# A change to a kernel

A Trainium2 kernel in Tile. Each change is traced through the code before it is run; then its result is given, and at the end why.

## The inputs

From the reference program:

~~~python
D_MODEL = 1024
BATCH = 1
SEQ = 512
DEPTH = 2
GROUP_WIDTH = D_MODEL // 4
MIX_WIDTH = 4 * GROUP_WIDTH
FOX_HEADS = 4
FOX_HEAD_DIM = GROUP_WIDTH // FOX_HEADS
Q_BLOCK = 128
GLA_HEADS = 4
GLA_DV = GROUP_WIDTH // GLA_HEADS
GLA_DK = GLA_DV // 2
GLA_GATE_RANK = 16
GLA_GATE_TAU = 16.0
GLA_CHUNK = 64
MLA_HEADS = 4
MLA_NOPE_DIM = 64
MLA_ROPE_DIM = 32
MLA_V_DIM = GROUP_WIDTH // MLA_HEADS
MLA_Q_LORA = 256
MLA_KV_LORA = 128
ROPE_THETA = 10000.0
SSM_D_INNER = GROUP_WIDTH
SSM_HEAD_DIM = 64
SSM_HEADS = SSM_D_INNER // SSM_HEAD_DIM
SSM_GROUPS = 2
SSM_STATE = 128
SSM_CONV = 4
SSM_CHUNK = 128
SSM_CONV_DIM = SSM_D_INNER + 2 * SSM_GROUPS * SSM_STATE
FFN_HIDDEN = -(-8 * D_MODEL // (3 * 256)) * 256
EPS = 1e-6
IN_COLS = sum(IN_SPLITS)
kernel_name = "hybrid_fox_gla_mla_ssd_block"
~~~

The reference program's inputs, by name, type and shape:

~~~text
x: float32 [1, 512, 1024]
positions: int32 [1, 512]
norm1: float32 [2, 1024]
w_in: float32 [2, 1024, 3000]
fox_f_bias: float32 [2, 4]
gla_gate_w2: float32 [2, 16, 128]
gla_gate_b: float32 [2, 128]
gla_out_norm: float32 [2, 64]
mla_q_norm: float32 [2, 256]
mla_w_uq: float32 [2, 256, 384]
mla_kv_norm: float32 [2, 128]
mla_w_ukv: float32 [2, 128, 512]
ssm_conv_w: float32 [2, 4, 768]
ssm_conv_b: float32 [2, 768]
ssm_dt_bias: float32 [2, 4]
ssm_A_log: float32 [2, 4]
ssm_D: float32 [2, 4]
ssm_norm: float32 [2, 256]
w_out: float32 [2, 1024, 1024]
norm2: float32 [2, 1024]
w_gate: float32 [2, 1024, 2816]
w_up: float32 [2, 1024, 2816]
w_down: float32 [2, 2816, 1024]
final_norm: float32 [1024]
~~~

## The kernel

This version passes the check below. Parts that the changes do not touch are left out, as marked.

~~~python
import numpy as np
import concourse.bass as bass
import concourse.tile as tile
from concourse import mybir
AF = mybir.ActivationFunctionType
ALU = mybir.AluOpType
F32 = mybir.dt.float32
F32R = mybir.dt.float32r
I32 = mybir.dt.int32
PSUM = bass.MemoryType.PSUM
P = 128
T = 512
NB = T // P
D = 1024
KC = D // P
HID = 2816
HC = HID // P
EPS = 1e-6
FQ, FK, FV, FF = 0, 256, 512, 768
GQ, GK, GV, GR, GG = 772, 900, 1028, 1284, 1540
MCQ, MCKV, MKR = 1556, 1812, 1940
SZ, SXBC, SDT = 1972, 2228, 2996
NEG = -1.0e30
TAU = 16.0
AHEAD = 2
# ... lines 26 to 32 stand in the diff
    return False
def _rope_inv():
    return np.float32(10000.0) ** (-(np.arange(16, dtype=np.float32) / np.float32(16.0)))
def _consts():
    c = np.zeros((P, 2), np.float32)
    d = np.arange(P) % 32
    c[:, 0] = _rope_inv()[d % 16]
    c[:, 1] = np.where(d < 16, -1.0, 1.0)
    return c
# ... lines 42 to 50 left out
def trunk(tc, I, out, depth=2, dbg=None):
    nc = tc.nc
    PE, V, S, G = nc.tensor, nc.vector, nc.scalar, nc.gpsimd
    def blk(i, n=P):
        return slice(i * n, (i + 1) * n)
    from contextlib import ExitStack
    with ExitStack() as es:
        pool = lambda name, bufs=1, **k: es.enter_context(tc.tile_pool(name=name, bufs=bufs, **k))
        cp = pool("const")
        xp = pool("resid")
        ap = pool("act", bufs=8)
        wp = pool("weights", bufs=3)
        sp = pool("small", bufs=1)
        mp = pool("mix", bufs=1)
        pj = pool("psum_proj", bufs=2, space=PSUM)
        pm = pool("psum_mix", bufs=4, space=PSUM)
        pa = pool("psum_acc", bufs=2, space=PSUM)
        def ps_proj(name):
            return pj.tile([P, T], F32, tag="pj", name=name)
        def ps_mix(name):
# ... lines 71 to 78 stand in the diff
        ident = cp.tile([P, P], F32, name="ident")
        G.affine_select(ident, ones, pattern=[[-1, P]], compare_op=ALU.is_equal, fill=0.0, base=0,
                        channel_multiplier=1)
# ... lines 82 to 88 stand in the diff
                        channel_multiplier=-1)
        maskA = cp.tile([P, T], F32, name="maskA")
        V.memset(maskA, 0.0)
        G.affine_select(maskA[:, 384:512], zeros, pattern=[[-1, P]], compare_op=ALU.is_ge, fill=-NEG, base=0,
                        channel_multiplier=1)
        ones_h = cp.tile([P, P], F32, name="ones_h")
        V.memset(ones_h, 0.0)
        V.memset(ones_h[0:64, 0:64], 1.0)
        V.memset(ones_h[64:128, 64:128], 1.0)
        bdiag = cp.tile([P, P], F32, name="bdiag")
        V.memset(bdiag, 0.0)
        for h in range(4):
            V.memset(bdiag[32 * h:32 * h + 32, blk(h % 2, 64)], 1.0)
        gmask = cp.tile([P, 4, 64], I32, name="gmask")
        for half in range(2):
            V.tensor_copy(gmask[64 * half:64 * half + 64],
                          tri[64 * half:64 * half + 64, 64 * half:64 * half + 64].unsqueeze(1).broadcast_to((64, 4, 64)))
        restart = cp.tile([P, 8, 64], F32, name="restart")
        V.memset(restart, 1.0)
        V.memset(restart[:, :, 0:1], 0.0)
        sel = cp.tile([40, 4, P], F32R, name="sel")
        for h in range(4):
            V.tensor_tensor(sel[:, h, :], ident[0:40, 4 + h:5 + h].broadcast_to((40, P)),
                            ident[0:40, 36 + h:37 + h].broadcast_to((40, P)), op=ALU.add)
        S.preload_act_table_set(ACT_SET)
        xb = []
# ... lines 115 to 124 stand in the diff
        nc.scalar.dma_start(prow[32:80, :], I["ssm_conv_w"].rearrange("l t (k p) -> (l t k) p", p=P))
        nc.scalar.dma_start(prow[80:92, :], I["ssm_conv_b"].rearrange("l (k p) -> (l k) p", p=P))
        nc.scalar.dma_start(prow[92:94, :], I["gla_gate_b"])
        nc.scalar.dma_start(prow[94:98, :], I["mla_q_norm"].rearrange("l (k p) -> (l k) p", p=P))
        nc.scalar.dma_start(prow[98:100, :], I["mla_kv_norm"])
        nc.scalar.dma_start(prow[100:104, :], I["ssm_norm"].rearrange("l (k p) -> (l k) p", p=P))
        nc.scalar.dma_start(prow[104:112, :], I["final_norm"].rearrange("(k p) -> k p", p=P))
        for half in range(2):
            nc.scalar.dma_start(prow[112:114, blk(half, 64)], I["gla_out_norm"])
        bc = cp.tile([P, 2, 16], F32, name="bc")
        for i, nm in enumerate(("fox_f_bias", "ssm_dt_bias", "ssm_A_log", "ssm_D")):
# ... lines 136 to 142 stand in the diff
        pps = ps_mix("pps")
        PE.transpose(pps[:, 0:P], prow, ident)
        pc = cp.tile([P, P], F32, name="pc")
        V.tensor_copy(pc, pps[:, 0:P])
        col = lambda i: pc[:, i:i + 1]
        dcol = cp.tile([P, 2, 2], F32, name="dcol")
        for c in range(2):
            for hh in range(2):
                V.tensor_copy(dcol[blk(hh, 64), :, c:c + 1],
                              bc[blk(hh, 64), :, 12 + 2 * c + hh:13 + 2 * c + hh])
        gsgn = cp.tile([P, 8], F32, name="gsgn")
        V.memset(gsgn[:, 0:4], -1.0)
        V.memset(gsgn[:, 4:8], 1.0)
        gbias = cp.tile([P, 2, 8], F32, name="gbias")
        gfac = cp.tile([P, 2, 8], F32, name="gfac")
        V.tensor_tensor(gbias, bc[:, :, 0:8], gsgn.unsqueeze(1).broadcast_to((P, 2, 8)), op=ALU.mult)
        V.memset(gfac, -1.0)
        S.activation(gfac[:, :, 4:8], bc[:, :, 8:12], AF.Exp)
# ... lines 161 to 167 stand in the diff
            V.tensor_scalar(kk, kk, -12582912.0, None, op0=ALU.add)
            for c in _pieces():
                V.scalar_tensor_tensor(ang, kk, -c, ang, op0=ALU.mult, op1=ALU.add)
            pi = float(np.nextafter(np.float32(np.pi), np.float32(0)))
            V.tensor_scalar(ang, ang, pi, -pi, op0=ALU.min, op1=ALU.max)
            V.scalar_tensor_tensor(ab, ang, -1.0, ang, op0=ALU.mult, op1=ALU.max)
            V.tensor_scalar(ab, ab, -1.0, float(np.pi / 2), op0=ALU.mult, op1=ALU.add)
            S.activation(cs[64:96], ab[64:96], AF.Sin)
            S.activation(cs[96:128], ang[96:128], AF.Sin)
            V.tensor_scalar(cs[96:128], cs[96:128], rc[96:128, 1:2], None, op0=ALU.mult)
            V.memset(cs[0:64], 1.0)
        class Weights:
            def __init__(self):
                self.queue, self.ready, self.n = [], [], 0
            def add(self, load, nk, ncol, pack=None):
                self.queue.append((load, nk, ncol, pack))
            def fetch(self):
# ... lines 185 to 187 left out
                raw = wp.tile([P, 1024], F32, tag="wr", name=f"wr{i}")
                load(raw[:, :n].rearrange("p (k c) -> p k c", k=nk), raw)
                h = wp.tile([P, 1024], F32R, tag="wh", name=f"wh{i}")
                lo = wp.tile([P, 1024], F32R, tag="wl", name=f"wl{i}")
                if pack is None:
                    S.copy(h[:, :n], raw[:, :n])
                    E = G if on_pool(i) else V
                    E.tensor_tensor(lo[:, :n], raw[:, :n], h.bitcast(F32)[:, :n], op=ALU.subtract)
                else:
                    for dst, src in pack:
                        S.copy(dst(h), src(raw))
                        V.tensor_tensor(dst(lo), src(raw), dst(h.bitcast(F32)), op=ALU.subtract)
                    nk, ncol = pack_shape[nk, ncol]
                    n = nk * ncol
                self.ready.append(tuple(t[:, :n].rearrange("p (k c) -> p k c", k=nk) for t in (h, lo)))
# ... lines 203 to 208 left out
        def add_block(*srcs):
# ... lines 210 to 216 left out
            W.add(load, nk, srcs[0].shape[1])
        def add_small(l):
            def load(v, raw):
                G.memset(raw, 0.0)
                w = I["w_in"][l].rearrange("(k p) c -> p k c", p=P)
# ... lines 222 to 224 left out
            W.add(load, KC, P)
        def add_mla(l):
            v8 = lambda t, n: t[:, :8 * n].rearrange("p (k c) -> p k c", k=8)
            cut = lambda a, n, w: (lambda t: v8(t, w)[:, :, a:a + n])
            W.add(lambda v, raw: nc.sync.dma_start(v, I["mla_w_uq"][l].rearrange("(k p) c -> p k c", p=P)), 2, 384,
# ... lines 230 to 232 left out
            W.add(lambda v, raw: nc.sync.dma_start(raw[:, :512], I["mla_w_ukv"][l]), 1, 512,
                  [(dst(i), src(i)) for i in range(2)])
        def layer_weights(l):
            win, wout = I["w_in"][l], I["w_out"][l]
            cols = lambda c0: add_block(win[:, c0:c0 + P])
            add_small(l)
            for c0 in FRONT_COLS + (GQ, GK):
                cols(c0)
            tok = lambda c0: (add_block(win[0:512, c0:c0 + 256]), add_block(win[512:1024, c0:c0 + 256]))
            tok(GV)
            for c0 in (MCKV, MCQ, MCQ + P, FK, FQ):
                cols(c0)
            tok(FV)
            cols(FK + P)
            cols(FQ + P)
# ... lines 248 to 253 left out
            for j0, j1 in HID_PARTS:
                for j in range(j0, j1):
                    add_block(I["w_gate"][l][:, blk(j)])
                    add_block(I["w_up"][l][:, blk(j)])
                for m in range(KC):
                    add_block(I["w_down"][l, j0 * P:j1 * P, blk(m)])
        for l in range(depth):
            layer_weights(l)
        def prod(ps, w, act, c0=0):
            wh, wl = w
            n = len(act)
            for k, (ah, al) in enumerate(act):
                PE.matmul(ps, lhsT=wh[:, k, c0:c0 + P], rhs=ah, start=k == 0, stop=False)
                PE.matmul(ps, lhsT=wl[:, k, c0:c0 + P], rhs=ah, start=False, stop=False)
                PE.matmul(ps, lhsT=wh[:, k, c0:c0 + P], rhs=al, start=False, stop=k == n - 1)
        def prod_tok(ps, parts, b):
            n = len(parts)
            for k, ((ah, al), wh, wl) in enumerate(parts):
# ... lines 272 to 280 stand in the diff
            S.activation(t, r, AF.Square)
            V.scalar_tensor_tensor(v, t, -0.5, v, op0=ALU.mult, op1=ALU.mult)
            V.scalar_tensor_tensor(r, v, 1.5, r, op0=ALU.add, op1=ALU.mult)
            return r
        class Norm:
            def __init__(self, g0, name, final=False):
                self.g0, self.name, self.final, self.act = g0, name, final, []
            def chunk(self, k):
                name, g = self.name, col(self.g0 + k)
                ah = ap.tile([P, T], F32 if self.final else F32R, tag="ah", name=f"{name}h{k}")
                S.activation(ah, xT[k], AF.Copy, scale=g)
                if not self.final:
                    al = ap.tile([P, T], F32R, tag="al", name=f"{name}l{k}")
                    V.scalar_tensor_tensor(al, xT[k], g, ah.bitcast(F32), op0=ALU.mult, op1=ALU.subtract)
                    ah = (ah, al)
                self.act.append(ah)
                if k == 0:
# ... lines 298 to 311 stand in the diff
                PE.matmul(pr[:, b:b + 1], lhsT=r[0:1, blk(b)], rhs=onec[0:1], start=True, stop=True)
            c = sp.tile([P, 4], F32, tag="rcol", name=name)
# ... lines 314 to 320 stand in the diff
            S.copy(h, src)
            V.tensor_tensor(lo, src, h.bitcast(F32), op=ALU.subtract)
            return h, lo
        def joint_gates(l, sm, res):
            ps = ps_mix(f"jg{l}")
            for b in range(NB):
                PE.transpose(ps[:, 8 * b:8 * b + 8], sm[0:8, blk(b)], ident[0:8, 0:8])
            j = lambda nm: sp.tile([P, 4, 8], F32, tag=f"j{nm}", name=f"j{nm}{l}")
            f2 = lambda t: t.rearrange("p b c -> p (b c)")
            bcast = lambda t: t.unsqueeze(1).broadcast_to((P, 4, 8))
            y, e, s, s2, p, spl, a, csum, tot = (j(n) for n in ("y", "e", "s", "q", "p", "sp", "a", "cs", "tot"))
            V.tensor_tensor(y, ps[:, 0:32].rearrange("p (b c) -> p b c", b=4), bcast(gsgn), op=ALU.mult)
            V.tensor_tensor(y, y, bcast(gbias[:, l, :]), op=ALU.add)
            V.scalar_tensor_tensor(e, y, -1.0, y, op0=ALU.mult, op1=ALU.max)
            S.activation(e, e, AF.Exp, scale=-1.0)
            V.tensor_scalar(s, e, 2.0, None, op0=ALU.add)
# ... lines 337 to 340 left out
            for k in range(7, 0, -1):
                V.scalar_tensor_tensor(p, p, 2.0 / (2 * k + 1), s2, op0=ALU.add, op1=ALU.mult)
            V.scalar_tensor_tensor(p, p, 2.0, s, op0=ALU.add, op1=ALU.mult)
            V.scalar_tensor_tensor(spl, y, 0.0, p, op0=ALU.max, op1=ALU.add)
# ... lines 345 to 347 left out
            PE.matmul(pc_[:, 0:32], lhsT=tri, rhs=f2(a), start=True, stop=True)
            PE.matmul(pc_[:, 32:64], lhsT=ones, rhs=f2(a), start=True, stop=True)
            V.tensor_copy(f2(csum), pc_[:, 0:32])
            V.tensor_copy(f2(tot), pc_[:, 32:64])
            pre = sp.tile([P, 3, 4], F32, tag="jpre", name=f"jpre{l}")
            V.tensor_copy(pre[:, 0, :], tot[:, 0, 0:4])
            for b in (1, 2):
                V.tensor_tensor(pre[:, b, :], pre[:, b - 1, :], tot[:, b, 0:4], op=ALU.add)
            V.tensor_tensor(csum[:, 1:4, 0:4], csum[:, 1:4, 0:4], pre, op=ALU.add)
            yield
            pr = ps_mix(f"jr{l}")
            for b in range(NB):
                PE.transpose(pr[0:8, blk(b)], csum[:, b, :], ident)
            rows = sm[0:8]
            S.copy(rows, pr[0:8, :])
            rr = sp.tile([40, T], F32R, tag="jrr", name=f"jrr{l}")
# ... lines 364 to 366 left out
            ncs = sp.tile([P, 4, 4], F32, tag="jn", name=f"jn{l}")
            V.tensor_scalar(ncs, csum[:, :, 4:8], -1.0, None, op0=ALU.mult)
            dec = sp.tile([P, 4, 4], F32, tag="jd", name=f"jd{l}")
            V.tensor_tensor(dec, ncs, tot[:, :, 4:8], op=ALU.add)
            res.update(rows=rows, rr=rr, spl=spl, ncs=ncs, dec=dec, tot=tot)
        def ssm(l, fr, g_, res):
            rr, spl, ncs, dec, tot = (g_[n] for n in ("rr", "spl", "ncs", "dec", "tot"))
            z, xs, Bm, Cm = fr[0:2], fr[2:4], fr[4:6], fr[6:8]
            S.activation(dec, dec, AF.Exp)
# ... lines 376 to 382 stand in the diff
                for b in (b0, b0 + 1):
                    for c in range(2):
                        PE.transpose(ps[:, blk(2 * (b - b0) + c)], xs[c][:, blk(b)], ident)
                v4 = lambda t: t.rearrange("p (b h d) -> p b h d", b=2, h=4)
                bc4 = lambda t: t.unsqueeze(3).broadcast_to((P, 2, 4, 64))
                V.tensor_tensor(v4(xdt[b0 // 2]), v4(ps), bc4(spl[:, b0:b0 + 2, 4:8]), op=ALU.mult)
                V.tensor_tensor(v4(xdc[b0 // 2]), v4(ps), bc4(dec[:, b0:b0 + 2, :]), op=ALU.mult)
            yield
            for g in range(2):
                ps = ps_mix(f"bt{l}_{g}")
                for b in range(3):
                    PE.transpose(ps[:, blk(b)], Bm[g][:, blk(b)], ident)
                S.copy(bt[g][:, 0:384], ps[:, 0:384])
            yield
            sv = [st[0][:, 0:256], st[0][:, 256:512], st[1][:, 0:256]]
            for b in range(3):
                ps = ps_mix(f"st{l}_{b}")
                for g in range(2):
                    PE.matmul(ps[:, blk(g)], lhsT=bt[g][:, blk(b)], rhs=xdc[b // 2][:, blk(2 * (b % 2) + g)], start=True,
                              stop=True)
                if b == 0:
                    V.tensor_copy(sv[0], ps[:, 0:256])
                else:
                    for h in range(4):
                        V.scalar_tensor_tensor(sv[b][:, blk(h, 64)], sv[b - 1][:, blk(h, 64)], etot[:, b, h:h + 1],
                                               ps[:, blk(h, 64)], op0=ALU.mult, op1=ALU.add)
            yield
            for g in range(2):
                sc = ps_mix(f"sc{l}_{g}")
                for b in range(NB):
# ... lines 413 to 428 stand in the diff
                    for b in range(NB):
                        S.activation(w[:, b, :], w[:, b, :], AF.Exp, bias=ncs[:, b, h:h + 1])
                    V.tensor_tensor(wf, wf, scs, op=ALU.mult)
                    yield
                    ys = y[blk(hh, 64), :]
                    for b in range(NB):
                        PE.matmul(ys[:, blk(b)], lhsT=xdt[b // 2][:, blk(4 * (b % 2) + h, 64)], rhs=w[:, b, :],
                                  start=False, stop=False, skip_group_check=True)
                        if b:
                            PE.matmul(ys[:, blk(b)], lhsT=sv[b - 1][:, blk(h, 64)], rhs=ce[:, blk(b - 1)],
                                      start=False, stop=True, skip_group_check=True)
# ... lines 440 to 476 stand in the diff
            G.tensor_tensor(eq, eq, q, op=ALU.mult)
            yield
# ... lines 479 to 497 stand in the diff
                for t, src, ed, half in ((qs, q, eqd, second), (ks, k, ekd, first)):
                    G.memset(t, 0.0)
                    V.tensor_tensor(half(t, 0), half(src, a), half(e32, a), op=ALU.mult)
                    V.tensor_tensor(first(t, 32), first(src, a), first(ed, a), op=ALU.mult)
                    V.tensor_tensor(second(t, 64), second(src, a), second(ed, a), op=ALU.mult)
                return qs, ks
            st = [None]
            for c in range(7):
                hp = 64 * (c % 2)
                ps = ps_mix(f"gs{l}_{c}")
                PE.matmul(ps[:, 0:256], lhsT=kt[hp:hp + 64, blk(c // 2)],
                          rhs=v[c // 4][hp:hp + 64, blk(c // 2 % 2, 256)], start=True, stop=True)
                s = mp.tile([P, P], F32, tag=f"gst{c}", name=f"gst{l}_{c}")
                for pr in range(2):
                    sl = blk(pr, 64)
                    V.tensor_tensor(s[sl], ps[sl, blk(pr)], bdiag[sl], op=ALU.mult)
                if c:
                    V.scalar_tensor_tensor(s, st[-1], eg[:, c:c + 1], s, op0=ALU.mult, op1=ALU.add)
                st.append(s)
                if c % 2:
                    yield
            for pr in range(2):
                o = ps_acc(f"go{l}_{pr}")
                V.memset(o, 0.0)
                for hh in range(2):
                    h = 2 * pr + hh
                    qs, ks = roles(h)
                    pt = ps_mix(f"ga{l}_{h}")
                    for c in range(8):
# ... lines 527 to 533 stand in the diff
                        sl = blk(hf, 64)
                        V.copy_predicated(at[sl, :, sl], gmask[sl],
                                          pt[sl, 0:256].rearrange("p (c i) -> p c i", c=4))
                    yield
                    for b in range(NB):
                        PE.matmul(o[blk(hh, 64), blk(b)], lhsT=v[b // 2][:, blk(4 * (b % 2) + h, 64)], rhs=at[:, b, :],
                                  start=False, stop=False, skip_group_check=True)
# ... lines 541 to 552 stand in the diff
                res.append(t)
        def attention(l, nm, kd, qh, kh, v, res):
            def front(h, qb):
# ... lines 556 to 562 stand in the diff
                S.activation(s[:, :n], s[:, :n], AF.Exp, scale=-1.0, bias=mx[:, 0:1], accum_out=mx[:, 1:2])
                V.reciprocal(mx[:, 1:2], mx[:, 1:2])
                V.tensor_scalar(s[:, :n], s[:, :n], mx[:, 1:2], None, op0=ALU.mult)
                return s
            def back(h, qb, s, o):
                n, u = (qb + 1) * P, f"{nm}{l}_{h}_{qb}"
# ... lines 569 to 575 stand in the diff
                              rhs=t[:, blk(kb)], start=False, stop=kb == qb, skip_group_check=True)
            blocks = [(h, qb) for h in range(4) for qb in range(NB)]
            o, held = None, []
            for i in range(len(blocks) + LOOKAHEAD):
                if i < len(blocks):
                    held.append(front(*blocks[i]))
                if i >= LOOKAHEAD:
                    h, qb = blocks[i - LOOKAHEAD]
                    if (h % 2, qb) == (0, 0):
                        o = ps_acc(f"{nm}o{l}_{h // 2}")
                        V.memset(o, 0.0)
                    back(h, qb, held.pop(0), o)
                    if (h % 2, qb) == (1, NB - 1):
                        res.append(mix_operand(o, f"{nm}{l}_{h // 2}"))
                yield
        def latents(l, cq, ckv, res):
# ... lines 592 to 610 stand in the diff
                res[nm] = parts
                yield
        class Runner:
            def __init__(self):
                self.act = []
            def start(self, gen, rate=1):
                self.act.append((gen, rate))
            def step(self):
                for item in list(self.act):
                    for _ in range(item[1]):
                        if next(item[0], self) is self:
# ... lines 622 to 627 left out
        xT = [xp.tile([P, T], F32, name=f"xT{k}") for k in range(KC)]
        norm = Norm(0, "n1_0")
        for k in range(KC):
            ps = ps_proj(f"xt_{k}")
            for b in range(NB):
                PE.transpose(ps[:, blk(b)], xb[b][k // 4][:, blk(k % 4)], ident)
# ... lines 634 to 638 left out
        for l in range(depth):
            act, r = norm.finish()
            ps = ps_proj(f"sm{l}")
            prod(ps, W.get(), act)
            sm = sp.tile([P, T], F32, tag="sm", name=f"sm{l}")
            V.tensor_tensor(sm, ps, r, op=ALU.mult)
            gates = {}
            R.start(joint_gates(l, sm, gates))
            R.step()
            rcol = token_column(r, f"rcol{l}")
            rg, fr = [], []
# ... lines 650 to 666 stand in the diff
                    rope_tables()
                R.step()
            with tc.issue_after(silu.ins):
                S.preload_act_table_set(ACT_SET)
            mix_a = {"s": [], "g": []}
            Gl = []
# ... lines 673 to 687 stand in the diff
                    ps = ps_proj(f"{tag}p{l}_{b}")[:, 0:256]
                    prod_tok(ps, parts, b)
                    S.activation(v[b // 2][:, blk(b % 2, 256)], ps, AF.Copy, scale=rcol[:, b:b + 1])
# ... lines 691 to 702 stand in the diff
            rows = gates["rows"]
            fqh, fkh = [], []
            mix_f, mix_m = [], []
            for c in range(2):
                for dst, nm, scale, one, row in ((fkh, "fkh", 1.0, -1.0, 64), (fqh, "fqh", -0.125, 1.0, 65)):
                    ps = ps_proj(f"{nm}p{l}_{c}")
# ... lines 709 to 715 stand in the diff
                        nc.gpsimd.dma_start(t[row:row + 1], rows[h:h + 1])
                        dst.append(t)
                    R.step()
                if c == 0:
                    fv = tokens("fv")
                    R.start(attention(l, "f", 66, fqh, fkh, fv, mix_f), RATE_F)
            R.drain(g_lat)
            wq = W.get()
            mqh = []
# ... lines 725 to 744 stand in the diff
                V.tensor_tensor(mkh[0][64:96], x[64:96], x2[64:96], op=ALU.add)
# ... lines 746 to 752 stand in the diff
                S.copy(mv[b // 2][:, blk(b % 2, 256)], ps)
            R.step()
            g_m = attention(l, "m", P, mqh, mkh, mv, mix_m)
            R.start(g_m, RATE_M)
            norm = Norm(16 + l * 8, f"n2_{l}")
            ops = [mix_operand(t, f"mo{l}_{i}") for i, t in enumerate(mix_a["s"] + mix_a["g"])]
            for i in range(4):
                w = W.get()
                for c in range(2):
# ... lines 762 to 764 left out
                    V.tensor_tensor(xT[m], xT[m], ps, op=ALU.add)
                    R.step()
            for nm, ops in (("f", mix_f), ("m", mix_m)):
                if nm == "m":
                    R.drain(g_m)
                for i in range(2):
                    w = W.get()
                    for c in range(4):
                        m = 4 * i + c
                        ps = ps_proj(f"o{nm}{l}_{m}")
                        prod(ps, w, ops, c0=c * P)
                        V.tensor_tensor(xT[m], xT[m], ps, op=ALU.add)
                        R.step()
                        if nm == "m":
                            norm.chunk(m)
            act, r = norm.finish()
            last_layer = l == depth - 1
            norm = Norm(104, "nf", final=True) if last_layer else Norm((l + 1) * 8, f"n1_{l + 1}")
            for j0, j1 in HID_PARTS:
                us = []
# ... lines 785 to 799 stand in the diff
                if j1 == HC:
                    with tc.issue_after(silu.ins):
                        S.preload_act_table_set(ACT_SET)
                for m in range(KC):
                    ps = ps_proj(f"d{l}_{j0}_{m}")
                    prod(ps, W.get(), us)
                    V.tensor_tensor(xT[m], xT[m], ps, op=ALU.add)
                    if j1 == HC:
                        norm.chunk(m)
        xg, r = norm.finish()
        rcol = token_column(r, "frcol")
        for b in range(NB):
            for half in range(2):
# ... lines 813 to 819 stand in the diff
                    S.activation(o, ps, AF.Copy, scale=rcol[:, b:b + 1])
                nc.sync.dma_start(out[0, blk(b), half * 512:half * 512 + 512], o)
_INS = ["x", "positions", "norm1", "w_in", "fox_f_bias", "gla_gate_w2", "gla_gate_b", "gla_out_norm",
        "mla_q_norm", "mla_w_uq", "mla_kv_norm", "mla_w_ukv", "ssm_conv_w", "ssm_conv_b", "ssm_dt_bias",
        "ssm_A_log", "ssm_D", "ssm_norm", "w_out", "norm2", "w_gate", "w_up", "w_down", "final_norm"]
def kernel(**inputs):
    import concourse.bacc as bacc
    from concourse.bass_utils import run_bass_kernel_spmd
# ... lines 828 to 830 left out
    I = {}
    for n in _INS + ["rope_const"]:
        a = arrays[f"in_{n}_dram"]
        I[n] = nc.dram_tensor(f"in_{n}_dram", a.shape, mybir.dt.from_np(a.dtype), kind="ExternalInput").ap()
    out = nc.dram_tensor("out_0_dram", (1, T, D), F32, kind="ExternalOutput").ap()
    with tile.TileContext(nc) as tc:
        trunk(tc, I, out)
    r = run_bass_kernel_spmd(nc, [arrays], core_ids=[0])
    return r.results[0]["out_0_dram"]
~~~

## The check

Each version is built for the chip and then run in the instruction-level simulator with its race detector on. The run must end, and the outputs must be finite and agree with the reference within bounds. A version can fail by a data race, a semaphore race, a deadlock, NaN or inf, wrong values, a read of memory that it has not written, or a refusal by the build. The simulator fills memory that was never written with NaN and refuses most reads of bytes that still belong to an earlier tile. Tile gives a tile its slot at its first write; tiles of one tag take their slots in the order in which the code first writes them, while other ready work may be reordered; a deadlock over slots is found when the kernel is built.

## Change 1, to the kernel above

~~~diff
--- before.py
+++ after.py
@@ -26,7 +26,7 @@
 LOOKAHEAD = 2
 RATE_F, RATE_M = 2, 2
 FRONT_COLS = (GR, GR + 128, SZ, SZ + 128) + tuple(SXBC + 128 * j for j in range(6))
-N_X = 48
+RINGS = dict(a=8, b=8, l=8, m=4, gv=2, fv=2, gg=1, gq=1, as_=3, at=2, g=5, f=4)
 ACT_SET = "natural_log_exp_and_others"
 HID_PARTS = ((0, 8), (8, 15), (15, 22))
 def on_pool(i):
@@ -71,8 +71,8 @@
             return pm.tile([P, T], F32, tag="pm", name=name)
         def ps_acc(name):
             return pa.tile([P, T], F32, tag="pa", name=name)
-        def tmp(name, cols=T, dt=F32, parts=P):
-            return mp.tile([parts, cols], dt, tag="x", bufs=N_X, name=name)
+        def tmp(tag, name, cols=T, dt=F32, parts=P):
+            return mp.tile([parts, cols], dt, tag=tag, bufs=RINGS[tag], name=name)
         ones = cp.tile([P, P], F32, name="ones")
         V.memset(ones, 1.0)
         onec = ones[:, 0:1]
@@ -82,7 +82,7 @@
         tri = cp.tile([P, P], F32, name="tri")
         G.affine_select(tri, ones, pattern=[[1, P]], compare_op=ALU.is_ge, fill=0.0, base=0,
                         channel_multiplier=-1)
-        zeros = tmp("zeros", P)
+        zeros = tmp("f", "zeros", P)
         V.memset(zeros, 0.0)
         maskT = cp.tile([P, P], F32, name="maskT")
         G.affine_select(maskT, zeros, pattern=[[1, P]], compare_op=ALU.is_ge, fill=NEG, base=0,
@@ -115,10 +115,10 @@
         for b in range(NB):
             xb.append([])
             for half in range(2):
-                t = tmp(f"x_{b}_{half}")
+                t = tmp("a", f"x_{b}_{half}")
                 nc.sync.dma_start(t, I["x"][0, blk(b), blk(half, T)])
                 xb[b].append(t)
-        prow = tmp("prow", P)
+        prow = tmp("f", "prow", P)
         V.memset(prow, 0.0)
         for src, r0, n in (("norm1", 0, 16), ("norm2", 16, 16)):
             nc.scalar.dma_start(prow[r0:r0 + n, :], I[src].rearrange("l (k p) -> (l k) p", p=P))
@@ -136,7 +136,7 @@
             nc.gpsimd.dma_start(bc[:, :, 4 * i:4 * i + 4], I[nm].unsqueeze(0).broadcast_to((P, 2, 4)))
         w2 = cp.tile([48, 2, P], F32, name="w2")
         nc.gpsimd.dma_start(w2[32:48], I["gla_gate_w2"].rearrange("l r c -> r l c"))
-        posi = tmp("posi", T, I32)
+        posi = tmp("g", "posi", T, I32)
         nc.gpsimd.dma_start(posi, I["positions"].broadcast_to((P, T)))
         rc = cp.tile([P, 2], F32, name="rc")
         nc.gpsimd.dma_start(rc, I["rope_const"])
@@ -161,7 +161,7 @@
         V.tensor_scalar(gfac[:, :, 4:8], gfac[:, :, 4:8], -1.0, None, op0=ALU.mult)
         cs = cp.tile([P, T], F32, name="cs")
         def rope_tables():
-            ang, kk, ab = tmp("ang"), tmp("kk"), tmp("ab")
+            ang, kk, ab = tmp("g", "ang"), tmp("g", "kk"), tmp("g", "ab")
             V.tensor_copy(ang, posi)
             V.tensor_scalar(ang, ang, rc[:, 0:1], None, op0=ALU.mult)
             V.tensor_scalar(kk, ang, float(1.0 / (2.0 * np.pi)), 12582912.0, op0=ALU.mult, op1=ALU.add)
@@ -272,9 +272,9 @@
                 PE.matmul(ps, lhsT=ah[:, blk(b)], rhs=wh, start=k == 0, stop=False)
                 PE.matmul(ps, lhsT=ah[:, blk(b)], rhs=wl, start=False, stop=False)
                 PE.matmul(ps, lhsT=al[:, blk(b)], rhs=wh, start=False, stop=k == n - 1)
-        def rsqrt(ps, n, name, r=None):
-            v, t = tmp(f"{name}v"), tmp(f"{name}t")
-            r = tmp(f"{name}r") if r is None else r
+        def rsqrt(ps, n, tag, name, r=None):
+            v, t = tmp(tag, f"{name}v"), tmp(tag, f"{name}t")
+            r = tmp(tag, f"{name}r") if r is None else r
             V.tensor_scalar(v, ps, 1.0 / n, EPS, op0=ALU.mult, op1=ALU.add)
             S.activation(t, v, AF.Ln)
             S.activation(r, t, AF.Exp, scale=-0.5)
@@ -298,14 +298,14 @@
                     self.acc = sp.tile([P, T], F32, tag="nacc", name=f"{name}acc")
                     S.activation(self.acc, xT[k], AF.Square)
                 else:
-                    sq = tmp(f"{name}q{k}")
+                    sq = tmp("f", f"{name}q{k}")
                     S.activation(sq, xT[k], AF.Square)
                     G.tensor_tensor(self.acc, self.acc, sq, op=ALU.add)
             def finish(self):
                 ps = ps_mix(f"{self.name}ms")
                 PE.matmul(ps, lhsT=ones, rhs=self.acc, start=True, stop=True)
                 r = sp.tile([P, T], F32, tag="rn", name=f"{self.name}r")
-                return self.act, rsqrt(ps, D, self.name, r)
+                return self.act, rsqrt(ps, D, "f", self.name, r)
         def token_column(r, name):
             pr = ps_mix(f"{name}p")
             for b in range(NB):
@@ -314,7 +314,7 @@
             V.tensor_copy(c, pr[:, 0:4])
             return c
         def mix_tile(name):
-            return tmp(f"{name}mix")
+            return tmp("m", f"{name}mix")
         def mix_operand(src, name):
             h = ap.tile([P, T], F32R, tag="ah", name=f"{name}mh")
             lo = ap.tile([P, T], F32R, tag="al", name=f"{name}ml")
@@ -376,7 +376,7 @@
             V.tensor_tensor(dec, dec, spl[:, :, 4:8], op=ALU.mult)
             etot = sp.tile([P, 4, 4], F32, tag="jet", name=f"jet{l}")
             S.activation(etot, tot[:, :, 4:8], AF.Exp)
-            lt = lambda nm: tmp(f"{nm}{l}")
+            lt = lambda nm: tmp("l", f"{nm}{l}")
             xdt, xdc, bt, st = ([lt(f"{nm}{i}") for i in range(2)] for nm in ("xdt", "xdc", "bt", "st"))
             for b0 in (0, 2):
                 ps = ps_mix(f"xt{l}_{b0}")
@@ -413,16 +413,16 @@
                     PE.matmul(sc[:, blk(b)], lhsT=Bm[g][:, blk(b)], rhs=Cm[g][:, blk(b)], start=True, stop=True)
                 y = ps_acc(f"y{l}_{g}")
                 V.memset(y, 0.0)
-                scs = tmp(f"scs{l}_{g}")
+                scs = tmp("as_", f"scs{l}_{g}")
                 S.copy(scs, sc)
                 for hh in range(2):
                     h = 2 * g + hh
                     pb = ps_mix(f"pb{l}_{h}")
                     PE.matmul(pb, lhsT=sel[:, h, :], rhs=rr, start=True, stop=True)
-                    ce = tmp(f"ce{l}_{h}", 384)
+                    ce = tmp("as_", f"ce{l}_{h}", 384)
                     S.activation(ce, pb[:, P:T], AF.Exp)
                     G.tensor_tensor(ce, ce, Cm[g][:, P:T], op=ALU.mult)
-                    wf = tmp(f"sw{l}_{h}")
+                    wf = tmp("as_", f"sw{l}_{h}")
                     w = wf.rearrange("p (b l) -> p b l", b=4)
                     V.tensor_tensor(w, pb.rearrange("p (b l) -> p b l", b=4),
                                     maskT.unsqueeze(1).broadcast_to((P, 4, P)), op=ALU.add)
@@ -440,37 +440,37 @@
                 t = mix_tile(f"ssm{l}_{g}")
                 V.scalar_tensor_tensor(t, xs[g], dcol[:, l, g:g + 1], y, op0=ALU.mult, op1=ALU.add)
                 G.tensor_tensor(t, t, z[g], op=ALU.mult)
-                q = tmp(f"sq{l}_{g}")
+                q = tmp("as_", f"sq{l}_{g}")
                 S.activation(q, t, AF.Square)
                 yield
                 pn = ps_mix(f"sn{l}_{g}")
                 PE.matmul(pn, lhsT=ones, rhs=q, start=True, stop=True)
-                rn = rsqrt(pn, P, f"sn{l}_{g}")
+                rn = rsqrt(pn, P, "as_", f"sn{l}_{g}")
                 V.scalar_tensor_tensor(t, t, col(100 + 2 * l + g), rn, op0=ALU.mult, op1=ALU.mult)
                 res.append(t)
         def gla_gate(l, sm, res):
             pg = ps_mix(f"gg{l}")
             PE.matmul(pg, lhsT=w2[32:48, l, :], rhs=sm[32:48, :], start=True, stop=True)
             b2 = col(92 + l)
-            mn, e = tmp(f"gmn{l}"), tmp(f"ge{l}")
+            mn, e = tmp("g", f"gmn{l}"), tmp("g", f"ge{l}")
             V.tensor_scalar(mn, pg, b2, 0.0, op0=ALU.add, op1=ALU.min)
             S.activation(e, pg, AF.Abs, bias=b2)
             S.activation(e, e, AF.Exp, scale=-1.0)
             S.activation(e, e, AF.Ln, bias=onec)
             G.tensor_tensor(mn, mn, e, op=ALU.subtract)
             yield
-            Gc = tmp(f"gG{l}")
+            Gc = tmp("gg", f"gG{l}")
             V.tensor_tensor_scan(Gc, restart.rearrange("p c t -> p (c t)"), mn, 0.0, op0=ALU.mult, op1=ALU.add)
             res.append(Gc)
         def gla(l, q, k, v, rg, Gc, res):
             c8 = lambda t: t.rearrange("p (c t) -> p c t", c=8)
             c16 = lambda t: t.rearrange("p (c t) -> p c t", c=16)
             G8, G16 = c8(Gc), c16(Gc)
-            dl, ek = tmp(f"gdl{l}"), tmp(f"gek{l}")
+            dl, ek = tmp("g", f"gdl{l}"), tmp("g", f"gek{l}")
             V.tensor_tensor(c8(dl), G8, G8[:, :, 63:64].broadcast_to((P, 8, 64)), op=ALU.subtract)
             S.activation(ek, dl, AF.Exp, scale=-1.0 / TAU)
             G.tensor_tensor(ek, ek, k, op=ALU.mult)
-            eq = tmp(f"gq{l}")
+            eq = tmp("gq", f"gq{l}")
             S.activation(eq, Gc, AF.Exp, scale=1.0 / TAU)
             eg = sp.tile([P, 8], F32, tag="geg", name=f"geg{l}")
             V.tensor_copy(eg.unsqueeze(2), c8(eq)[:, :, 63:64])
@@ -479,19 +479,19 @@
             pk = ps_mix(f"gk{l}")
             for b in range(NB):
                 PE.transpose(pk[:, blk(b)], ek[:, blk(b)], ident)
-            kt = tmp(f"gkt{l}")
+            kt = tmp("at", f"gkt{l}")
             S.copy(kt, pk)
-            d, e32 = tmp(f"gd{l}"), tmp(f"ge32{l}")
+            d, e32 = tmp("g", f"gd{l}"), tmp("g", f"ge32{l}")
             V.tensor_tensor(c8(d), G8, G8[:, :, 31:32].broadcast_to((P, 8, 64)), op=ALU.subtract)
             S.activation(c8(e32)[:, :, 0:32], c8(d)[:, :, 0:32], AF.Exp, scale=-1.0 / TAU)
             S.activation(c8(e32)[:, :, 32:64], c8(d)[:, :, 32:64], AF.Exp, scale=1.0 / TAU)
-            d2, eqd, ekd = tmp(f"gd2{l}"), tmp(f"geqd{l}"), tmp(f"gekd{l}")
+            d2, eqd, ekd = tmp("g", f"gd2{l}"), tmp("g", f"geqd{l}"), tmp("g", f"gekd{l}")
             V.tensor_tensor(c16(d2), G16, G16[:, :, 15:16].broadcast_to((P, 16, 32)), op=ALU.subtract)
             S.activation(eqd, d2, AF.Exp, scale=1.0 / TAU)
             S.activation(ekd, d2, AF.Exp, scale=-1.0 / TAU)
             yield
             def roles(h):
-                qs, ks = (tmp(f"{nm}{l}_{h}", parts=96) for nm in ("gqs", "gks"))
+                qs, ks = (tmp("b", f"{nm}{l}_{h}", parts=96) for nm in ("gqs", "gks"))
                 a = 32 * h
                 first = lambda t, a: c8(t[a:a + 32])[:, :, 0:32]
                 second = lambda t, a: c8(t[a:a + 32])[:, :, 32:64]
@@ -527,7 +527,7 @@
                         hp = 64 * (c % 2)
                         PE.matmul(pt[hp:hp + 64, blk(c // 2, 64)], lhsT=ks[:, blk(c, 64)], rhs=qs[:, blk(c, 64)],
                                   start=True, stop=True)
-                    at = tmp(f"gat{l}_{h}")
+                    at = tmp("at", f"gat{l}_{h}")
                     G.memset(at, 0.0)
                     at = at.rearrange("p (b i) -> p b i", b=4)
                     for hf in range(2):
@@ -541,12 +541,12 @@
                 for c in range(1, 8):
                     PE.matmul(o[:, blk(c, 64)], lhsT=st[c][blk(pr, 64), :], rhs=eq[blk(pr, 64), blk(c, 64)],
                               start=False, stop=True, skip_group_check=True)
-                sq = tmp(f"gsq{l}_{pr}")
+                sq = tmp("g", f"gsq{l}_{pr}")
                 S.activation(sq, o, AF.Square)
                 yield
                 pn = ps_mix(f"gn{l}_{pr}")
                 PE.matmul(pn, lhsT=ones_h, rhs=sq, start=True, stop=True)
-                rn = rsqrt(pn, 64, f"gn{l}_{pr}")
+                rn = rsqrt(pn, 64, "g", f"gn{l}_{pr}")
                 t = mix_tile(f"gla{l}_{pr}")
                 V.scalar_tensor_tensor(t, o, col(112 + l), rn, op0=ALU.mult, op1=ALU.mult)
                 G.tensor_tensor(t, t, rg[pr], op=ALU.mult)
@@ -556,7 +556,7 @@
                 n, u = (qb + 1) * P, f"{nm}{l}_{h}_{qb}"
                 ps = ps_mix(f"s{u}")
                 PE.matmul(ps[:, :n], lhsT=qh[h][:kd, blk(qb)], rhs=kh[h][:kd, :n], start=True, stop=True)
-                s = tmp(f"as{u}")
+                s = tmp("as_", f"as{u}")
                 mx = sp.tile([P, 2], F32, tag="amx", bufs=8, name=f"mx{u}")
                 V.tensor_tensor_reduce(s[:, :n], ps[:, :n], maskA[:, T - n:], 1.0, 3.0e38, ALU.add, ALU.min,
                                        accum_out=mx[:, 0:1])
@@ -569,7 +569,7 @@
                 pt = ps_mix(f"pt{u}")
                 for kb in range(qb + 1):
                     PE.transpose(pt[:, blk(kb)], s[:, blk(kb)], ident)
-                t = tmp(f"at{u}")
+                t = tmp("at", f"at{u}")
                 S.copy(t[:, :n], pt[:, :n])
                 for kb in range(qb + 1):
                     PE.matmul(o[blk(h % 2, 64), blk(qb)], lhsT=v[kb // 2][:, blk(4 * (kb % 2) + h, 64)],
@@ -592,19 +592,19 @@
             for nm, chunks, g0 in (("k", [ckv], 98 + l), ("q", cq, 94 + 2 * l)):
                 sqs = []
                 for i, c in enumerate(chunks):
-                    sq = tmp(f"msq{nm}{l}_{i}")
+                    sq = tmp("f", f"msq{nm}{l}_{i}")
                     S.activation(sq, c, AF.Square)
                     sqs.append(sq)
                 if len(sqs) == 2:
                     G.tensor_tensor(sqs[0], sqs[0], sqs[1], op=ALU.add)
                 ps = ps_mix(f"mn{nm}{l}")
                 PE.matmul(ps, lhsT=ones, rhs=sqs[0], start=True, stop=True)
-                rn = rsqrt(ps, P * len(chunks), f"mr{nm}{l}")
+                rn = rsqrt(ps, P * len(chunks), "f", f"mr{nm}{l}")
                 parts = []
                 for i, c in enumerate(chunks):
                     V.scalar_tensor_tensor(c, c, col(g0 + i), rn, op0=ALU.mult, op1=ALU.mult)
-                    h = tmp(f"m{nm}h{l}_{i}", dt=F32R)
-                    lo = tmp(f"m{nm}l{l}_{i}", dt=F32R)
+                    h = tmp("l", f"m{nm}h{l}_{i}", dt=F32R)
+                    lo = tmp("l", f"m{nm}l{l}_{i}", dt=F32R)
                     S.copy(h, c)
                     V.tensor_tensor(lo, c, h.bitcast(F32), op=ALU.subtract)
                     parts.append((h, lo))
@@ -650,17 +650,17 @@
             for j in range(10):
                 ps = ps_proj(f"ft{l}_{j}")
                 prod(ps, W.get(), act)
-                a = tmp(f"fa{l}_{j}")
+                a = tmp("f", f"fa{l}_{j}")
                 if j < 4:
                     V.tensor_tensor(a, ps, r, op=ALU.mult)
                 else:
-                    c = tmp(f"cv{l}_{j}")
+                    c = tmp("f", f"cv{l}_{j}")
                     V.tensor_tensor(c, ps, r, op=ALU.mult)
                     wc = lambda t: col(32 + l * 24 + t * 6 + j - 4)
                     S.activation(a, c, AF.Identity, scale=wc(3), bias=col(80 + l * 6 + j - 4))
                     for n in (1, 2, 3):
                         V.scalar_tensor_tensor(a[:, n:], c[:, :T - n], wc(3 - n), a[:, n:], op0=ALU.mult, op1=ALU.add)
-                o = tmp(f"fo{l}_{j}")
+                o = tmp("b" if j < 2 else "a", f"fo{l}_{j}")
                 silu = S.activation(o, a, AF.Silu)
                 (rg if j < 2 else fr).append(o)
                 if l == 0 and j == 1:
@@ -673,15 +673,15 @@
             R.start(gla_gate(l, sm, Gl))
             R.start(ssm(l, fr, gates, mix_a["s"]), 2)
             R.step()
-            def plain(name, scale=1.0):
+            def plain(tag, name, scale=1.0):
                 ps = ps_proj(f"{name}{l}")
                 prod(ps, W.get(), act)
-                t = tmp(f"{name}t{l}")
+                t = tmp(tag, f"{name}t{l}")
                 V.scalar_tensor_tensor(t, ps, scale, r, op0=ALU.mult, op1=ALU.mult)
                 R.step()
                 return t
             def tokens(tag):
-                v = [tmp(f"{tag}{l}_{i}") for i in range(2)]
+                v = [tmp(tag, f"{tag}{l}_{i}") for i in range(2)]
                 ws = [W.get(), W.get()]
                 parts = [(act[k], ws[k // 4][0][:, k % 4, :], ws[k // 4][1][:, k % 4, :]) for k in range(KC)]
                 for b in range(NB):
@@ -691,12 +691,12 @@
                     if b % 2:
                         R.step()
                 return v
-            gq = plain("gq", 32.0 ** -0.5)
-            gk = plain("gk")
+            gq = plain("b", "gq", 32.0 ** -0.5)
+            gk = plain("b", "gk")
             gv = tokens("gv")
             R.start(gla(l, gq, gk, gv, rg, Gl[0], mix_a["g"]), 2)
-            ckv = plain("mckv")
-            cq = [plain(f"mcq{c}") for c in range(2)]
+            ckv = plain("f", "mckv")
+            cq = [plain("f", f"mcq{c}") for c in range(2)]
             lat = {}
             g_lat = latents(l, cq, ckv, lat)
             R.start(g_lat)
@@ -709,7 +709,7 @@
                     prod(ps, W.get(), act)
                     for hh in range(2):
                         h, sl = 2 * c + hh, blk(hh, 64)
-                        t = tmp(f"{nm}{l}_{h}", parts=66)
+                        t = tmp("a", f"{nm}{l}_{h}", parts=66)
                         ev = V.scalar_tensor_tensor(t[0:64], ps[sl], scale, r[sl], op0=ALU.mult, op1=ALU.mult)
                         with tc.issue_after(ev.ins):
                             V.memset(t[64:66], one)
@@ -725,20 +725,20 @@
             for hd in range(4):
                 ps = ps_proj(f"uq{l}_{hd}")
                 prod(ps, wq, lat["q"], c0=hd * P)
-                t = tmp(f"mqh{l}_{hd}")
+                t = tmp("b", f"mqh{l}_{hd}")
                 V.scalar_tensor_tensor(t, ps, -(96.0 ** -0.5), cs, op0=ALU.mult, op1=ALU.mult)
                 mqh.append(t)
                 if hd % 2:
                     R.step()
             wk = W.get()
-            mkh = [tmp(f"mkh{l}_{hd}") for hd in range(4)]
+            mkh = [tmp("b", f"mkh{l}_{hd}") for hd in range(4)]
             for c in range(2):
                 ps = ps_proj(f"uk{l}_{c}")
                 prod(ps, wk, lat["k"], c0=c * P)
                 S.copy(mkh[2 * c][0:64], ps[0:64])
                 last = V.tensor_copy(mkh[2 * c + 1][0:64], ps[64:128])
             R.step()
-            x, x2 = tmp(f"mrx{l}"), tmp(f"mrx2{l}")
+            x, x2 = tmp("f", f"mrx{l}"), tmp("f", f"mrx2{l}")
             V.tensor_tensor(x[64:128], sm[64:128], cs[64:128], op=ALU.mult)
             S.copy(x2[64:96], x[96:128])
             with tc.issue_after(last.ins):
@@ -746,7 +746,7 @@
             V.tensor_copy(mkh[0][96:128], mkh[0][64:96])
             for hd in range(1, 4):
                 V.tensor_copy(mkh[hd][64:128], mkh[0][64:128])
-            mv = [tmp(f"mv{l}_{i}") for i in range(2)]
+            mv = [tmp("l", f"mv{l}_{i}") for i in range(2)]
             for b in range(NB):
                 ps = ps_proj(f"uv{l}_{b}")[:, 0:256]
                 prod_tok(ps, [(lat["k"][0], wk[0][:, 0, 256:512], wk[1][:, 0, 256:512])], b)
@@ -785,15 +785,15 @@
                 for j in range(j0, j1):
                     pg = ps_proj(f"g{l}_{j}")
                     prod(pg, W.get(), act)
-                    t, s = tmp(f"ft{l}_{j}"), tmp(f"fs{l}_{j}")
+                    t, s = tmp("f", f"ft{l}_{j}"), tmp("f", f"fs{l}_{j}")
                     V.tensor_tensor(t, pg, r, op=ALU.mult)
                     silu = S.activation(s, t, AF.Silu)
                     G.tensor_tensor(s, s, r, op=ALU.mult)
                     pu = ps_proj(f"u{l}_{j}")
                     prod(pu, W.get(), act)
                     V.tensor_tensor(t, pu, s, op=ALU.mult)
-                    uh = tmp(f"uh{l}_{j}", dt=F32R)
-                    ul = tmp(f"ul{l}_{j}", dt=F32R)
+                    uh = tmp("a", f"uh{l}_{j}", dt=F32R)
+                    ul = tmp("b", f"ul{l}_{j}", dt=F32R)
                     S.copy(uh, t)
                     V.tensor_tensor(ul, t, uh.bitcast(F32), op=ALU.subtract)
                     us.append((uh, ul))
@@ -813,7 +813,7 @@
                 ps = ps_proj(f"fo{b}_{half}")
                 for k in range(4):
                     PE.transpose(ps[:, blk(k)], xg[4 * half + k][:, blk(b)], ident)
-                o = tmp(f"foo{b}_{half}")
+                o = tmp("g", f"foo{b}_{half}")
                 if half:
                     V.tensor_scalar(o, ps, rcol[:, b:b + 1], None, op0=ALU.mult)
                 else:
~~~

### Trace

1. Hunks in order.
- `N_X = 48` becomes `RINGS`, twelve tags.
- `tmp` gains a tag; slots come from `RINGS[tag]`.
- `zeros`, `prow` go to f; `x_*` to a; `posi`, `ang`, `kk`, `ab` to g.
- `rsqrt` takes a tag for `v`, `t`, `r`; Norm squares and the Norm `rsqrt` go to f.
- `mix_tile` goes to m; `lt` tiles to l; `scs`, `ce`, `sw`, `sq` and the ssm `rsqrt` to as_.
- gla_gate: `mn`, `e` in g, `Gc` in gg. gla: `eq` in gq, `kt` and `gat` in at, roles in b, the others in g.
- attention: `s` in as_, `t` in at.
- latents: squares and `rsqrt` in f, `h`/`lo` in l.
- Front loop: `a`, `c` in f, `o` in b or a. `plain` takes a tag: gq, gk in b; ckv, cq in f. Tokens use gv, fv; fkh/fqh a; mqh/mkh b; mrx f; mv l.
- FFN: `t`, `s` in f, `uh` in a, `ul` in b. Output: `foo` in g.

2. Space and names. 8+8+8+4+2+2+1+1+3+2+5+4 = 48 slots, each at most 512 fp32 = 2 KiB per partition, the same 96 KiB as before. Each tag passed, including "gv" and "fv" through `tokens(tag)`, is a key of `RINGS`. No operand moves to another memory, and no instruction is added. What changes is which tiles compete for a slot.

3. Ring a, 8. The eight `x_*` tiles end at the `xt_` transposes. `fo` j = 2..9 are eight, held by ssm. Does ssm end before `fkh` is written? ssm has three opening yields and three per g, so ten `next` calls at rate 2, five steps: one after its start, gq, gk, two in `tokens("gv")`. It ends before fkh. Then fkh + fqh are 8, and `uh` at most 8 after attention f. This ring holds.

4. Ring b, 8. `rg` 2, gq, gk, and roles 2 per head: 6 live in code order. gla has 12 `next` calls at rate 2: ckv, cq0, cq1, the two c = 0 steps, then the first fv step ends it. So `mqh` 4 + `mkh` 4 find eight free slots. `R.drain(g_m)` precedes `ul`. Nothing blocks here.

5. Rings l, m, gv, fv, gg, gq. l: xdt, xdc, bt, st are 8, done with ssm; then 6 latents tiles + 2 mv are 8. m: 2 ssm + 2 gla, read by `mix_operand`. gv and fv have two tiles per layer, gg and gq one. All fit in code order.

6. Ring as_, 3. In ssm `scs`, `ce`, `wf` make 3; `v`, `t`, `r` make 3 after `q` is read by its matmul. Can attention f and m together jam it? f has done 12 iterations when m starts. In the next step f12, f13, m0 fill the ring and m1 waits, holding one `pm` bank; f14 holds a second. The transpose tile of f12 takes a third of four, and `back` of f12 frees `s`, letting m1 in. Then f13 frees for f14, m0 for f15, m1 for m2. It moves along.

7. Ring at, 2: `kt` is read by the state matmuls before the first `gat`; each attention `t` lives inside one `back`. Ring g, 5: in gla with pr = 0, `e32`, `eqd`, `ekd` are still needed by roles(2) and roles(3), and `rsqrt(pn, 64, "g", ...)` asks for `v`, `t`, `r`: six. Is that a cycle? roles(2) and roles(3) read q, k and those three only, and their four b slots are free once heads 0 and 1 are done (4 + 4 = 8). They need nothing from `r`, so they can run ahead and release all three. Tight, but no dependency closes the loop.

8. Ring f, 4, quiet uses. `zeros` and `prow` end in the prologue. Norm squares live one at a time; the Norm `rsqrt` passes its own `r`, so `v` and `t` only. Front `a` and `c`: 2. FFN `t`, `s`: 2.

9. Ring f in latents. `ckv = plain("f", "mckv")` and `cq = [plain("f", f"mcq{c}") for c in range(2)]` are written first: 3 of 4 slots. Then, for nm = "k":
- `sq = tmp("f", ...)`: `S.activation(sq, c, AF.Square)` takes slot 4. The matmul with `rhs=sqs[0]` reads it, and it is released.
- `rn = rsqrt(ps, P * len(chunks), "f", ...)`: `V.tensor_scalar(v, ps, ...)` takes slot 4 again. Live: ckv, cq0, cq1, v.
- `S.activation(t, v, AF.Ln)` is the first write of `t`: a fifth tile. `r` would be a sixth.

10. Can any of the four holders leave before `t`, as roles could in step 7?
- `v` is read again by `V.scalar_tensor_tensor(v, t, -0.5, v, ...)`, after `t`.
- ckv is read by `V.scalar_tensor_tensor(c, c, col(g0 + i), rn, ...)`, with `rn` = `r`, computed from `t`; then the `h`/`lo` split reads it.
- cq0 and cq1 are read by the same line for nm = "q", whose `rn` needs that pass's own `v`, `t`, `r`. Those are f tiles written later in code than the k pass's `t`, and one tag's tiles are first written in code order.

Every holder waits on `t`, and `t` waits on a holder. No reordering of other work helps, since each release is a data dependant of `t` or stands behind it in the ring. The unseen lines of `Runner` decide only when latents is stepped, not these dependencies.

11. Remaining place: `mrx`, `mrx2` in f come after the drain of latents and would fit.

12. Weighing. Space, names and the other rings hold; the g ring survives only by reordering. The f ring has a closed cycle in layer 0 at the latents `rsqrt`, on every schedule: three latents hold slots while `rsqrt` needs three more out of four. The forecast is a slot deadlock, found when the kernel is built, before any value is computed.

Verdict before the run: it deadlocks (chance of passing: 3 in 100).

### Result

The version deadlocked.

~~~text
DeadlockException: Deadlock detected!
Tile mrk0t_1470 (needed by I-1473, InstActivation from kernel.py::279) is waiting for a slot of tag 'f' of pool 'mix' (bufs=4); all of that tag's slots are held by mckvt0_1224, mcq0t0_1285, mcq1t0_1341, mrk0v_1469.
Tile fo0_1_2098 (needed by I-2099, InstMemset from kernel.py::586) is waiting for a slot of tag 'pa' of pool 'psum_acc' (bufs=2); all of that tag's slots are held by fo0_0_1867, go0_1_1536.
Tile wh27_1999 (needed by I-2001, InstTensorCopy from kernel.py::193) is waiting for a slot of tag 'wh' of pool 'weights' (bufs=3); all of that tag's slots are held by wh24_1762, wh25_1821, wh26_1892.
Tile wr30_2404 (needed by I-2405, InstDMACopy from kernel.py::215) is waiting for a slot of tag 'wr' of pool 'weights' (bufs=3); all of that tag's slots are held by wr27_1996, wr28_2136, wr29_2281.
If the tiles on a line above must be live at the same time, raise bufs= for their tag or give some of them another tag.
  line 836, in kernel: with tile.TileContext(nc) as tc:
~~~

## Trying a fix

Steps 9 and 10 found this: `mrk0t_1470` is the Ln output `t` for I-1473, and the four 'f' holders are `mckvt0_1224`, `mcq0t0_1285`, `mcq1t0_1341` and `mrk0v_1469`. The latents `rsqrt` needs three slots from another ring; 'as_' lies idle between ssm and attention.

~~~diff
--- before.py
+++ after.py
@@ -600,5 +600,5 @@
                 ps = ps_mix(f"mn{nm}{l}")
                 PE.matmul(ps, lhsT=ones, rhs=sqs[0], start=True, stop=True)
-                rn = rsqrt(ps, P * len(chunks), "f", f"mr{nm}{l}")
+                rn = rsqrt(ps, P * len(chunks), "as_", f"mr{nm}{l}")
                 parts = []
                 for i, c in enumerate(chunks):
~~~

Ring f then peaks at four: three latents plus one square, later `cq` plus two squares once `ckv` is free. Ring as_ supplies exactly three for `v`, `t`, `r`; ssm ends during the gv tokens, and both latents passes are written before attention f starts. The total stays at 48 slots. The remaining risk is a jam the first hid: six tiles wanted in ring g, or two attentions sharing as_. Both appear to drain, so passing is likely. Chance of passing: 84 in 100.

The patched version passed the check.

The run confirms that tag `f` with four slots suffices once the latents `rsqrt` uses `as_`; the patched version was not run on a chip. It cures the fault and keeps all 48 slots. The price is a shared ring: those temporaries now queue behind ssm's and ahead of attention's. "needs three slots from another ring" is too strong, since two more `f` slots would also hold the six tiles. "idle between ssm and attention" guesses at left-out `Runner` lines.

## Why change 1 failed

The rule that decides the case is that a tag's tiles get their slots at first write, in code order, and a slot is freed only after its tile's last use. The first part is stated with the check, and the second is how the message's list of holders reads; the cycle comes from the code and the message. The `pa`, `wh` and `wr` lines are likely consequences. Before the change the same `latents` lines drew on the 48 shared slots of tag `x`, so these six tiles fitted.

On a chip. The build stops while the instructions are being ordered, so no program exists and nothing reaches a chip.

The trace in hindsight. Steps 9 and 10 decided it, and both hold. Recounted: the rings sum to 48, ssm takes ten `next` calls and gla twelve. Steps 3 and 4 lean on those calls, and step 6 on a like count for attention f, so all three rest partly on the left-out `Runner` lines. The doubts over ring `g` in step 7 and ring `as_` in step 6 are settled for the build by the run: the patched version keeps `g=5` and `as_=3`, and `as_` even carries the latents temporaries as well. In the failing build the overlap of the two attentions was likely not reached.

To carry over. When one shared tag is split into small rings, count for each ring the tiles that outlive a helper's call plus the helper's own temporaries. If they exceed the slots, check whether every holder's last use waits on the tile that is waiting, for instance through data, through a slot of another tag or through the order of first writes in the tag. One holder that does not wait on it can still free its slot.
